# A change to a kernel

A Trainium2 kernel in raw Bass. Each change is traced through the code before it is run; then its result is given, and at the end why.

## The inputs

From the reference program:

~~~python
D_MODEL = 1024
BATCH = 1
SEQ = 512
DEPTH = 1
CHUNK = 64
Q_BLOCK = 128
D_CONV = D_MODEL // 2
CONV_WIDTH = 31
N_DIFF_HEADS = 4
DIFF_HEAD_DIM = 64
VALUE_HEAD_DIM = 2 * DIFF_HEAD_DIM
D_ATTN = N_DIFF_HEADS * VALUE_HEAD_DIM
D_IN = 2 * D_CONV + 3 * D_ATTN
REL_BUCKETS = 32
REL_MAX_DIST = 128
N_EXPERTS = 32
TOP_K = 4
D_FF = D_MODEL
SWIGLU_LIMIT = 7.0
SWIGLU_ALPHA = 1.702
MOE_BLOCK = 128
EPS = 1e-5
kernel_name = "hybrid_conv_diffattn_moe_block"
_drawn_inputs = setup_inputs
def setup_inputs(seed: int = 0) -> dict:
    key = jax.random.key(seed)
    ks = jax.random.split(key, 21)
    f32 = jnp.float32
    def nrm(k, shape, scale):
        return jax.random.normal(k, shape, f32) * scale
    return {
        "x": nrm(ks[0], (BATCH, SEQ, D_MODEL), 1.0),
        "norm_mix_g": 1.0 + nrm(ks[1], (DEPTH, D_MODEL), 0.02),
        "w_in": nrm(ks[2], (DEPTH, D_MODEL, D_IN), D_MODEL ** -0.5),
        "conv_w": nrm(ks[3], (DEPTH, CONV_WIDTH, D_CONV), CONV_WIDTH ** -0.5),
        "conv_b": nrm(ks[4], (DEPTH, D_CONV), 0.01),
        "conv_ln_g": 1.0 + nrm(ks[5], (DEPTH, D_CONV), 0.02),
        "conv_ln_b": nrm(ks[6], (DEPTH, D_CONV), 0.01),
        "q_norm_g": 1.0 + nrm(ks[7], (DEPTH, 2, DIFF_HEAD_DIM), 0.02),
        "k_norm_g": 1.0 + nrm(ks[8], (DEPTH, 2, DIFF_HEAD_DIM), 0.02),
        "lambda_qk": nrm(ks[9], (DEPTH, 4, DIFF_HEAD_DIM), 0.1),
        "subln_g": 1.0 + nrm(ks[10], (DEPTH, VALUE_HEAD_DIM), 0.02),
        "rel_bias": nrm(ks[11], (REL_BUCKETS, N_DIFF_HEADS), 0.5),
        "w_out": nrm(ks[12], (DEPTH, D_CONV + D_ATTN, D_MODEL), (D_CONV + D_ATTN) ** -0.5),
        "norm_ffn_g": 1.0 + nrm(ks[13], (DEPTH, D_MODEL), 0.02),
        "router_w": nrm(ks[14], (DEPTH, D_MODEL, N_EXPERTS), D_MODEL ** -0.5),
        "router_b": nrm(ks[15], (DEPTH, N_EXPERTS), 0.01),
        "w_gate_up": nrm(ks[16], (DEPTH, N_EXPERTS, D_MODEL, 2 * D_FF), D_MODEL ** -0.5),
        "b_gate_up": nrm(ks[17], (DEPTH, N_EXPERTS, 2 * D_FF), 0.01),
        "w_down": nrm(ks[18], (DEPTH, N_EXPERTS, D_FF, D_MODEL), D_FF ** -0.5),
        "b_down": nrm(ks[19], (DEPTH, N_EXPERTS, D_MODEL), 0.01),
    }
def setup_inputs(seed=0):
    import zlib
    import numpy as np
    out = dict(_drawn_inputs(seed))
    spreads = {}
    factors = {'conv_b': 3.393, 'conv_ln_b': 3.882, 'router_b': 3.047, 'b_gate_up': 8.0, 'b_down': 8.0}
    for name, (base, spread) in spreads.items():
        noise = np.random.default_rng([zlib.crc32(name.encode()), seed]).standard_normal(out[name].shape)
        drawn = base * np.exp(spread * noise) if base else spread * noise
        out[name] = __import__('jax').numpy.asarray(drawn.astype(out[name].dtype))
    for name, factor in factors.items():
        out[name] = (out[name] * factor).astype(out[name].dtype)
    return out
~~~

## The kernel

This version passes the check below. Parts that the changes do not touch are left out, as marked.

~~~python
import math
from contextlib import ExitStack
import concourse.bass as bass
from concourse import mybir
F32 = mybir.dt.float32
F32R = mybir.dt.float32r
I32 = mybir.dt.int32
U32 = mybir.dt.uint32
ALU = mybir.AluOpType
ACT = mybir.ActivationFunctionType
AX = mybir.AxisListType
P = 128
S, D = 512, 1024
T, KT = S // P, D // P
# ... lines 15 to 18 left out
E, TOPK, FF = 32, 4, 1024
# ... lines 20 to 25 left out
ITEMS = E + EXTRA
PLACES = ITEMS + 4
NOWHERE = 1 << 20
REL = S + P
CW = 2048
RING, FRONT_RING, HI = 12, 6, 3
N_FRONT = 14
PER_ITEM = 12
UP, DOWN = 8, 4
# ... lines 35 to 50 left out
def build(nc, x, norm_mix_g, w_in, conv_w, conv_b, conv_ln_g, conv_ln_b, q_norm_g, k_norm_g,
          lambda_qk, subln_g, rel_bias, w_out, norm_ffn_g, router_w, router_b,
          w_gate_up, b_gate_up, w_down, b_down, onehot, out):
    ctx = ExitStack()
    with ctx:
        base = (nc.sbuf_base + 63) // 64 * 64
        def at(name, shape, dt, offset):
            return nc.alloc_sbuf_tensor_at(name, shape, dt, offset=base + offset)
        def sem(name):
            return ctx.enter_context(nc.semaphore(name))
        ring = at("ring", [P, RING, CW], F32, 0)
        wlo = at("wlo", [P, RING, CW], F32R, 0)
        whi = at("whi", [P, HI, CW], F32R, RING * CW * 4)
        c0 = (RING + HI) * CW * 4
        ident = at("ident", [P, P], F32, c0)
        ident_r = at("ident_r", [P, P], F32R, c0 + 512)
# ... lines 67 to 75 stand in the diff
        row_e = at("row_e", [P, E], F32, c0 + 5376)
        cw_sb = at("cw_sb", [P, 4, TAPS], F32, c0 + 5504)
        vecs = at("vecs", [P, 40], F32, c0 + 6016)
        thr = vecs[:, 28:29]
# ... lines 80 to 84 left out
        stat = at("stat", [P, 48], F32, c0 + 6176)
# ... lines 86 to 88 left out
        item_e = at("item_e", [P, PLACES], F32, c0 + 6368)
        item_e_i = at("item_e_i", [1, PLACES], I32, c0 + 6592)
        item_row_i = at("item_row_i", [1, PLACES], I32, c0 + 6816)
# ... lines 92 to 94 left out
        r0 = c0 + 7168
# ... lines 96 to 110 left out
        h1 = at("h1", [P, T, D], F32, r0)
# ... lines 112 to 135 left out
        lg = at("lg", [P, T, E], F32, k0)
        onehj = at("onehj", [P, 2, TOPK, E], F32, c0 + 3072)
        prod = at("prod", [P, TOPK, E], F32, k0 + 1024)
# ... lines 139 to 141 left out
        dest = at("dest", [P, T, TOPK], I32, k0 + 3456)
        payload = at("payload", [P, T, TOPK, 2], I32, k0 + 3520)
# ... lines 144 to 146 left out
        e96 = at("e96", [96, P], F32, r0 + 28672)
        r96 = at("r96", [96, P], F32, r0 + 29184)
        xg = at("xg", [P, D], F32, r0 + 16384)
        xT_hi = at("xT_hi", [P, KT, P], F32R, r0 + 20480)
        xT_lo = at("xT_lo", [P, KT, P], F32R, r0 + 24576)
        aT_hi = at("aT_hi", [P, KT, P], F32R, r0 + 28672)
        aT_lo = at("aT_lo", [P, KT, P], F32R, r0 + 32768)
# ... lines 154 to 163 stand in the diff
        bias_rows = nc.dram_tensor("bias_rows", [H, P * REL], F32).ap()
        hn_rows = nc.dram_tensor("hn_rows", [S, D], F32).ap()
        slot_table = nc.dram_tensor("slot_table", [E * S, 2], I32).ap()
        x_loaded = [sem(f"x_loaded{t}") for t in range(T)]
        slot_loaded = [sem(f"slot_loaded{s}") for s in range(RING)]
        tab_loaded, gmix_loaded, small_loaded = sem("tab_loaded"), sem("gmix_loaded"), sem("small_loaded")
        g_ffn_loaded, braw_loaded = sem("g_ffn_loaded"), sem("braw_loaded")
        bias_stored, bias_loaded = sem("bias_stored"), sem("bias_loaded")
        table_filled, hn_stored = sem("table_filled"), sem("hn_stored")
        consts, cast_step, dve_step, act_step = sem("consts"), sem("cast_step"), sem("dve_step"), sem("act_step")
        ss1_done, xs_done, xT_done, uhi_done, u_ready = (
            sem("ss1_done"), sem("xs_done"), sem("xT_done"), sem("uhi_done"), sem("u_ready"))
        tab_ready, brow_done, brow_evac, bias_masked, bhi_done, bias_split = (
            sem("tab_ready"), sem("brow_done"), sem("brow_evac"), sem("bias_masked"), sem("bhi_done"),
            sem("bias_split"))
        lam_sum, lam_exp = sem("lam_sum"), sem("lam_exp")
        hi_ready, lo_ready, chunk_used = sem("hi_ready"), sem("lo_ready"), sem("chunk_used")
        a_evac, g_sig, conv_in, conv_dve, conv_pool = (
            sem("a_evac"), sem("g_sig"), sem("conv_in"), sem("conv_dve"), sem("conv_pool"))
        cw_turned, cw_ready, products = sem("cw_turned"), sem("cw_ready"), sem("products")
        qk_evac, v_evac, qk_std, qk_scaled = sem("qk_evac"), sem("v_evac"), sem("qk_std"), sem("qk_scaled")
        qkT_done, qT_evac, kT_evac = sem("qkT_done"), sem("qT_evac"), sem("kT_evac")
        scores_done, max_ready, exp_done, pd_ready = (
            sem("scores_done"), sem("max_ready"), sem("exp_done"), sem("pd_ready"))
        pdT_done, pdT_evac, pv_done, o_evac, o_std, o_scaled = (
            sem("pdT_done"), sem("pdT_evac"), sem("pv_done"), sem("o_evac"), sem("o_std"), sem("o_scaled"))
        oT_done, oT_hi, mix_attn, tile_done, h1_conv = (
            sem("oT_done"), sem("oT_hi"), sem("mix_attn"), sem("tile_done"), sem("h1_conv"))
        mean_done, centred, squared, var_done, std_done, normed, silu_done, conv_hi, mix_conv = (
            sem("mean_done"), sem("centred"), sem("squared"), sem("var_done"), sem("std_done"),
            sem("normed"), sem("silu_done"), sem("conv_hi"), sem("mix_conv"))
        out_done, h1_done, payload_made = sem("out_done"), sem("h1_done"), sem("payload_made")
        ss2_done, hn_ready, hnT_done, hnT_evac, logits_done = (
            sem("ss2_done"), sem("hn_ready"), sem("hnT_done"), sem("hnT_evac"), sem("logits_done"))
        top_ready, gate_exp, mask_ready, rank_done, pay_ready, rows_scattered = (
            sem("top_ready"), sem("gate_exp"), sem("mask_ready"), sem("rank_done"), sem("pay_ready"),
            sem("rows_scattered"))
        e96_ready, count_done, flag_ready, prefix_done, tables_ready, items_done, items_ready = (
            sem("e96_ready"), sem("count_done"), sem("flag_ready"), sem("prefix_done"), sem("tables_ready"),
            sem("items_done"), sem("items_ready"))
        bhl_hi, bhl_ready = sem("bhl_hi"), sem("bhl_ready")
        first_slots = [sem(f"first_slots{n}") for n in range(4)]
        xg_cleared, next_slots, xg_loaded, move_step, gates_ready, y_scattered, y_free = (
# ... lines 207 to 217 stand in the diff
        SPLIT_TAP = 25
        POOL_TAPS = [(3, w) for w in range(1, TAPS)] + [(2, w) for w in range(SPLIT_TAP, TAPS)]
        dve_taps = [(c, w) for w in range(SPLIT_TAP) for c in (2, 0)]
        rest = [(0, w) for w in range(SPLIT_TAP, TAPS)]
# ... lines 222 to 234 left out
        def chunk(body, number):
            return body * PER_ITEM + number + N_FRONT
# ... lines 237 to 242 left out
        def _(sp):
            for t in range(T):
                sp.dma_start(h1[:, t, :], x[t * P:(t + 1) * P, :]).then_inc(x_loaded[t], 16)
            for c in range(N_FRONT):
# ... lines 247 to 252 left out
                if c >= FRONT_RING:
                    sp.wait_ge(chunk_used, c - FRONT_RING + 1)
# ... lines 255 to 270 left out
            for m in range(2 * UP + DOWN):
                if m == PER_ITEM - 3:
                    sp.wait_ge(hn_stored, 16 * T)
                if m == PER_ITEM - 1:
                    sp.wait_ge(xg_loaded, 16)
                if m >= PER_ITEM:
                    sp.wait_ge(chunk_used, chunk(0, m) - PER_ITEM + 1)
                elif m >= FRONT_RING:
                    last = max(c for c in range(N_FRONT) if c % FRONT_RING == slot(m))
                    sp.wait_ge(chunk_used, last + 1)
# ... lines 281 to 285 left out
            last = sp.value_load(last_item_i[0:1, 0:1], min_val=E - 1, max_val=ITEMS - 1)
            with sp.Fori(1, last) as b:
                e_next = sp.value_load(item_e_i[0:1, bass.ds(b + 1, 1)], min_val=0, max_val=E - 1)
                e_this = sp.value_load(item_e_i[0:1, bass.ds(b, 1)], min_val=0, max_val=E - 1)
                for k in range(UP):
                    sp.wait_ge(chunk_used, chunk(b, UP + k) - PER_ITEM + 1)
# ... lines 292 to 294 left out
                for j in range(DOWN):
                    n = 2 * UP + j
                    sp.wait_ge(chunk_used, chunk(b, n) - PER_ITEM + 1)
# ... lines 298 to 301 left out
            for j in range(DOWN):
                sp.wait_ge(chunk_used, chunk(last, UP + j) - PER_ITEM + 1)
# ... lines 304 to 307 left out
        def _(pool):
            n = 0
            def const(ins):
                nonlocal n
                n += 1
                ins.then_inc(consts, 1)
                pool.wait_ge(consts, n)
            const(nc.gpsimd.memset(ident[:, :], 0.0))
            const(nc.gpsimd.memset(tri[:, :], 1.0))
            const(nc.gpsimd.affine_select(out=ident[:, :], in_=ident[:, :], compare_op=ALU.not_equal,
                                          fill=1.0, base=0, pattern=[[-1, P]], channel_multiplier=1))
            const(nc.gpsimd.affine_select(out=tri[:, :], in_=tri[:, :], compare_op=ALU.is_gt,
                                          fill=0.0, base=0, pattern=[[1, P]], channel_multiplier=-1))
            const(nc.gpsimd.memset(eps, EPS))
            const(nc.gpsimd.memset(u_pad[:, :, 0:PAD], 0.0))
            const(nc.gpsimd.memset(inv_dc[:, :], 1.0 / DC))
            const(nc.gpsimd.memset(ones[:, :], 1.0))
            const(nc.gpsimd.memset(no_token[:, :, 0:1], NOWHERE))
            const(nc.gpsimd.memset(no_token[:, :, 1:2], 0))
            for b in range(3):
                const(nc.gpsimd.memset(thr[b * E:(b + 1) * E], float(P * (b + 1))))
            const(nc.gpsimd.iota(iota_e[:, :], pattern=[[1, E]], base=0, channel_multiplier=0,
                                 allow_small_or_imprecise_dtypes=True))
            const(nc.gpsimd.iota(row_e[:, :], pattern=[[S, E]], base=0, channel_multiplier=0,
                                 allow_small_or_imprecise_dtypes=True))
# ... lines 333 to 338 stand in the diff
            smalls = 0
            def small(dst, src):
                nonlocal smalls
                smalls += 1
# ... lines 343 to 358 left out
            nc.gpsimd.tensor_scalar(acc[:, 3, :], u_pad[:, 3, 0:S], cw_sb[:, 3, 0:1], cb[:, 3:4], ALU.mult,
                                    ALU.add).then_inc(conv_pool, 1)
            for n, (c, w) in enumerate(POOL_TAPS, 1):
# ... lines 362 to 365 left out
                nc.gpsimd.tensor_tensor(acc[:, c, :], acc[:, c, :], conv_tmp[:, n % 4, :],
                                        ALU.add).then_inc(conv_pool, 1)
# ... lines 368 to 370 left out
            pool.wait_ge(chunk_used, N_FRONT)
# ... lines 372 to 378 left out
            for t in range(T):
                pool.wait_ge(pay_ready, t + 1)
# ... lines 381 to 387 left out
            pool.wait_ge(rows_scattered, 16 * T * TOPK)
            last_token = pool.to_reg(S - 1)
            def gather(n, place):
                if isinstance(n, int) and n == 0:
                    pool.wait_ge(hn_stored, 16 * T)
# ... lines 393 to 400 left out
            def scatter(n, place):
                pool.wait_ge(y_ready, n + 1)
                pool.sem_inc(pool_passed, 1)
                pool.indirect_dma_start(
                    out=out, out_offset=bass.IndirectOffsetOnAxis(ap=slots[:, place, 0:1], axis=0),
                    in_=y_sb[:, :], in_offset=None, bounds_check=last_token,
                    oob_is_err=False, compute_op=ALU.add).then_inc(y_scattered, 16)
# ... lines 408 to 425 left out
            load_first_slots(0)
            pool.wait_ge(first_slots[0], 16)
            pool.sem_inc(gates_ready, 1)
# ... lines 429 to 434 stand in the diff
            pool.wait_ge(first_slots[3], 16)
            pool.wait_ge(out_stored, 16 * T)
            pool.wait_ge(items_ready, 1)
            last = pool.value_load(last_item_i[0:1, 0:1], min_val=E - 1, max_val=ITEMS - 1)
            with pool.Fori(1, last) as b:
                row_after = pool.value_load(item_row_i[0:1, bass.ds(b + 4, 1)], min_val=0, max_val=E * S - P)
# ... lines 441 to 446 left out
                pool.dma_start(slots[:, 4, :], slot_table[bass.ds(row_after, P), :]).then_inc(next_slots, 16)
            before_last = pool.value_load(last_item_i[0:1, 1:2], min_val=E - 2, max_val=ITEMS - 2)
            scatter(before_last, 0)
            scatter(last, 1)
            pool.wait_ge(next_slots, last * 16)
            pool.sem_inc(pool_passed, 1)
        @block.scalar
        def _(act):
# ... lines 455 to 459 left out
            for t in range(T):
                act.wait_ge(x_loaded[t], 16)
                nc.scalar.activation(xs[:, t, :], h1[:, t, :], ACT.Square, accum_out=ss1[:, t:t + 1]).then_inc(act_step, 1)
            act.wait_ge(act_step, T)
            nc.scalar.activation(rstd1[:, :], ss1[:, :], ACT.Sqrt, bias=eps, scale=1.0 / D).then_inc(ss1_done, 1)
            for h in range(H):
                act.wait_ge(brow_done, h + 1)
                nc.scalar.activation(rows_st[:, h, 0:512], bank(h), ACT.Copy).then_inc(brow_evac, 1)
                nc.scalar.activation(rows_st[:, h, 512:REL], bank(4 + h)[:, 0:REL - 512], ACT.Copy).then_inc(brow_evac, 1)
            def hi_front(c):
                act.wait_ge(slot_loaded[c % FRONT_RING], 16 * (c // FRONT_RING + 1))
                if c >= HI:
                    act.wait_ge(chunk_used, c - HI + 1)
                nc.scalar.activation(whi[:, c % HI, :], ring[:, c % FRONT_RING, :], ACT.Copy).then_inc(hi_ready, 1)
            hi_front(0)
            act.wait_ge(gmix_loaded, 16)
            for k in range(KT):
                act.wait_ge(xT_done, k + 1)
                nc.scalar.activation(uT_hi[:, k, :], bank(k), ACT.Copy, scale=gmix[:, k:k + 1]).then_inc(uhi_done, 1)
            hi_front(1)
            hi_front(2)
            nc.scalar.activation(ident_r[:, :], ident[:, :], ACT.Copy).then_inc(cast_step, 1)
            act.wait_ge(bias_masked, 1)
            nc.scalar.activation(bias_hi[:, :, :], bias_raw[:, :, :], ACT.Copy).then_inc(bhi_done, 1)
            hi_front(3)
            act.wait_ge(chunk_used, 2)
            for c in range(4):
                nc.scalar.activation(u_pad[:, c, PAD:PAD + S], bank(c), ACT.Copy).then_inc(a_evac, 1)
            hi_front(4)
            hi_front(5)
            act.wait_ge(chunk_used, 4)
# ... lines 491 to 511 left out
            def qk_out(which, tok, first_bank, used):
                act.wait_ge(chunk_used, used)
                for t in range(T):
# ... lines 515 to 518 left out
                    nc.scalar.activation(tok[:, t, :], bank(first_bank + t), ACT.Copy).then_inc(qk_evac, 1)
# ... lines 520 to 535 left out
            for h in range(H):
                act.wait_ge(qkT_done, h + 1)
                nc.scalar.activation(qT[:, h, :], bank(4 + h), ACT.Copy, scale=qg).then_inc(qT_evac, 1)
            act.wait_ge(chunk_used, 10)
            for t in range(T):
                nc.scalar.activation(v_tok[:, t, :], bank(t), ACT.Copy).then_inc(v_evac, 1)
# ... lines 542 to 553 left out
            def o_out(qb):
                act.wait_ge(pv_done, H * (qb + 1))
                nc.scalar.activation(o_tok[:, qb, :], bank(6), ACT.Copy).then_inc(o_evac, 1)
# ... lines 557 to 566 left out
            def silu():
# ... lines 568 to 572 left out
                nc.scalar.activation(uT_hi[:, 0:4, :], ln_tmp[:, :, :], ACT.Copy).then_inc(conv_hi, 1)
            beside = {SQUARE: square_centred, DEVIATION: deviation, SILU: silu, HI13: lambda: hi_front(13)}
            exps(0)
            for i in range(len(units)):
# ... lines 577 to 586 left out
                nc.scalar.activation(pdT[:, i % 2, 0:(qb + 1) * P], bank(4 + i % 2)[:, 0:(qb + 1) * P],
                                     ACT.Copy).then_inc(pdT_evac, 1)
# ... lines 589 to 600 left out
            for t in range(T):
                act.wait_ge(oT_done, t + 1)
                nc.scalar.activation(uT_hi[:, 4:8, t * P:(t + 1) * P], bank(t).rearrange("p (h c) -> p h c", h=H),
                                     ACT.Copy, scale=sg).then_inc(oT_hi, 1)
            def root(t):
                act.wait_ge(h1_done, t + 1)
                nc.scalar.activation(hn[:, t, :], h1[:, t, :], ACT.Square, accum_out=ss2[:, t:t + 1]).then_inc(act_step, 1)
                act.wait_ge(act_step, T + t + 1)
                nc.scalar.activation(rstd2[:, t:t + 1], ss2[:, t:t + 1], ACT.Sqrt, bias=eps, scale=1.0 / D).then_inc(ss2_done, 1)
            def turned(t):
                act.wait_ge(hnT_done, t + 1)
                if t >= 2:
# ... lines 613 to 619 stand in the diff
                act.wait_ge(top_ready, t + 1)
                nc.scalar.activation(gates[:, t, 0:4], top8[:, t, 0:4], ACT.Exp, bias=gates[:, t, 4:5],
                                     accum_out=gates[:, t, 5:6]).then_inc(gate_exp, 1)
            root(0)
# ... lines 624 to 633 left out
            turned(3)
            store(2)
            store(3)
            act.wait_ge(chunk_used, N_FRONT)
# ... lines 638 to 645 stand in the diff
                act.wait_ge(chunk_used, chunk(body, number) - HI + 1)
                nc.scalar.activation(whi[:, hi_of(number), :], ring[:, slot(number), :], ACT.Copy).then_inc(hi_ready, 1)
            def xgT_out(n):
                for half in range(2):
                    act.wait_ge(xgT_done, 2 * n + half + 1)
                    nc.scalar.activation(xT_hi[:, half * 4:half * 4 + 4, :], bank(6 + half), ACT.Copy).then_inc(xgT_hi, 1)
            def sigmoid(n):
                act.wait_ge(gate_ready, n + 1)
                if not (isinstance(n, int) and n == 0):
                    act.wait_ge(act_ready, n)
                nc.scalar.activation(sig[:, :], gate[:, :], ACT.Sigmoid, scale=ALPHA).then_inc(sig_ready, 1)
            def aT_out(n):
# ... lines 658 to 665 stand in the diff
                                     scale=slots[:, place, 1:2].bitcast(F32)).then_inc(y_ready, 1)
            def body(b, first=False):
# ... lines 668 to 674 stand in the diff
                for j in range(3):
                    hi_item(b, 2 * UP + j)
                xgT_out(b + 2)
                sigmoid(b + 1)
                hi_item(b, 2 * UP + 3)
# ... lines 680 to 693 stand in the diff
            with act.Fori(1, last) as b:
                body(b)
            before_last = act.value_load(last_item_i[0:1, 1:2], min_val=E - 2, max_val=ITEMS - 2)
# ... lines 697 to 706 stand in the diff
            def link(ins):
                nonlocal steps
                steps += 1
                ins.then_inc(dve_step, 1)
                dve.wait_ge(dve_step, steps)
            TT = nc.vector.tensor_tensor
# ... lines 713 to 716 left out
            for h in range(H):
                TS(tab_b[:, h, :], tab[:, h:h + 1].to_broadcast([BUCKETS, P]), 1.0 / SCALE, None, ALU.mult).then_inc(tab_ready, 1)
            dve.wait_ge(ss1_done, 1)
            link(nc.vector.reciprocal(rstd1[:, :], rstd1[:, :]))
            for t in range(T):
                TS(xs[:, t, :], h1[:, t, :], rstd1[:, t:t + 1], None, ALU.mult).then_inc(xs_done, 1)
# ... lines 723 to 727 left out
            for k in range(KT):
                dve.wait_ge(uhi_done, k + 1)
                STT(out=uT_lo[:, k, :], in0=bank(k), scalar=gmix[:, k:k + 1], in1=uT_hi[:, k, :].bitcast(F32),
                    op0=ALU.mult, op1=ALU.subtract).then_inc(u_ready, 1)
# ... lines 732 to 735 left out
            nc.vector.tensor_reduce(out=lam2[:, :], in_=lprod[:, :, :], axis=AX.X, op=ALU.add).then_inc(lam_sum, 1)
# ... lines 737 to 742 left out
            TT(bias_lo[:, :, :], bias_raw[:, :, :], bias_hi[:, :, :].bitcast(F32), ALU.subtract).then_inc(bias_split, 1)
# ... lines 744 to 748 left out
            TT(u_pad[:, :, PAD:], u_pad[:, :, PAD:], sig_g[:, :, :], ALU.mult).then_inc(conv_in, 1)
            tap = 0
            def conv(count):
                nonlocal tap
                for c, w in dve_taps[tap:tap + count]:
# ... lines 754 to 757 left out
                    if w == 0:
                        TS(acc[:, c, :], u_pad[:, c, 0:S], cw_sb[:, c, 0:1], cb[:, c:c + 1], ALU.mult,
                           ALU.add).then_inc(conv_dve, 1)
                    else:
                        dve.wait_ge(conv_dve, dve_taps.index((c, w - 1)) + 1)
                        STT(out=acc[:, c, :], in0=u_pad[:, c, w:w + S], scalar=cw_sb[:, c, w:w + 1],
                            in1=acc[:, c, :], op0=ALU.mult, op1=ALU.add).then_inc(conv_dve, 1)
                    tap += 1
            def qk_scale(which, tok):
# ... lines 767 to 769 left out
                TT(v, v, qk_rstd[:, which, :].unsqueeze(2).to_broadcast([P, T * 2 * H, DH]),
                   ALU.mult).then_inc(qk_scaled, 1)
# ... lines 772 to 784 left out
            for h in range(H):
                dve.wait_ge(qkT_done, H + h + 1)
                TS(kT[:, h, :], bank(4 + h), kg, None, ALU.mult).then_inc(kT_evac, 1)
# ... lines 788 to 791 left out
            def row_max(i):
# ... lines 793 to 795 left out
                link(nc.vector.tensor_reduce(
                    out=att[:, i % 2, 0:2],
                    in_=bank(2 * (i % 2), 2).rearrange("p (m k) -> p m k", m=2)[:, :, 0:nk],
                    axis=AX.X, op=ALU.max))
                TS(att[:, i % 2, 2:4], att[:, i % 2, 0:2], -SCALE, None, ALU.mult).then_inc(max_ready, 1)
            def difference(i):
# ... lines 802 to 811 left out
                STT(out=pd[:, i % 2, 0:nk], in0=prob[:, i % 2, 0, 0:nk], scalar=att[:, i % 2, 6:7],
                    in1=pd[:, i % 2, 0:nk], op0=ALU.mult, op1=ALU.add).then_inc(pd_ready, 1)
            def centre():
                dve.wait_ge(mean_done, 1)
                TT(acc[:, :, :], acc[:, :, :], bank(7).unsqueeze(1).to_broadcast([P, 4, S]), ALU.subtract).then_inc(centred, 1)
            def norm():
# ... lines 818 to 820 left out
                TT(acc[:, :, :], acc[:, :, :], std[:, :].unsqueeze(1).to_broadcast([P, 4, S]), ALU.mult).then_inc(normed, 1)
            def conv_lo():
                dve.wait_ge(conv_hi, 1)
                TT(uT_lo[:, 0:4, :], ln_tmp[:, :, :], uT_hi[:, 0:4, :].bitcast(F32), ALU.subtract).then_inc(mix_conv, 1)
            def add_tile(j):
# ... lines 826 to 828 left out
                else:
                    dve.wait_ge(chunk_used, 10 + n + 1)
                cols = slice(n * 512, (n + 1) * 512)
                TT(h1[:, t, cols], bank(7), h1[:, t, cols], ALU.add).then_inc(h1_conv, 1)
# ... lines 833 to 848 left out
            for t in range(T):
                v = o_tok[:, t, :].rearrange("p (h d) -> p h d", d=DV)
                TT(v, v, rstdo[:, t * H:(t + 1) * H].unsqueeze(2).to_broadcast([P, H, DV]), ALU.mult).then_inc(o_scaled, 1)
            add_tile(2 * T - 2)
            for t in range(T):
                cols = slice(t * P, (t + 1) * P)
                dve.wait_ge(oT_hi, t + 1)
                STT(out=uT_lo[:, 4:8, cols], in0=bank(t).rearrange("p (h c) -> p h c", h=H), scalar=sg,
                    in1=uT_hi[:, 4:8, cols].bitcast(F32), op0=ALU.mult, op1=ALU.subtract).then_inc(mix_attn, 1)
            lo_front(13)
            add_tile(2 * T - 1)
            def add_rest(t):
                if t < T - 1:
                    dve.wait_ge(out_done, t + 1)
                else:
                    dve.wait_ge(chunk_used, N_FRONT)
                if t == 0:
                    dve.wait_ge(h1_conv, 2 * T)
                TT(h1[:, t, :], bank(4 + 2 * (t % 2), 2), h1[:, t, :], ALU.add).then_inc(h1_done, 1)
            def normalise(t):
# ... lines 869 to 872 left out
                STT(out=hn[:, t, :], in0=h1[:, t, :], scalar=rstd2[:, t:t + 1], in1=g_ffn[:, :],
                    op0=ALU.mult, op1=ALU.mult).then_inc(hn_ready, 1)
            def choose(t):
# ... lines 876 to 879 left out
                TS(gates[:, t, 4:5], top8[:, t, 0:1], -1.0, None, ALU.mult).then_inc(top_ready, 1)
                link(nc.vector.max_index(out=idx8[:, :], in_max=top8[:, t, :], in_values=lg[:, t, :]))
                link(COPY(gates[:, t, 8:12], idx8[:, 0:4]))
                link(TT(ones_of, iota_e[:, :].unsqueeze(1).to_broadcast([P, TOPK, E]),
                        gates[:, t, 8:12].unsqueeze(2).to_broadcast([P, TOPK, E]), ALU.is_equal))
                link(nc.vector.tensor_reduce(out=mask[:, t, 0, :], in_=ones_of.rearrange("p j e -> p e j"),
                                             axis=AX.X, op=ALU.add))
                COPY(mask[:, t, 1:3, :], mask[:, t, 0:1, :].to_broadcast([P, 2, E])).then_inc(mask_ready, 1)
            def place(t):
                dve.wait_ge(rank_done, t + 1)
                link(TT(pos[:, :], bank(RANKS[t])[:, 0:E], row_e[:, :], ALU.add))
                link(TT(prod[:, :, :], onehj[:, t % 2], pos[:, :].unsqueeze(1).to_broadcast([P, TOPK, E]), ALU.mult))
                link(nc.vector.tensor_reduce(out=gates[:, t, 12:16], in_=prod[:, :, :], axis=AX.X, op=ALU.add))
                link(COPY(dest[:, t, :], gates[:, t, 12:16]))
                dve.wait_ge(gate_exp, t + 1)
                link(nc.vector.reciprocal(gates[:, t, 6:7], gates[:, t, 5:6]))
# ... lines 896 to 901 stand in the diff
            normalise(1)
            add_rest(2)
            normalise(2)
            choose(0)
# ... lines 906 to 913 stand in the diff
            place(3)
            dve.wait_ge(count_done, 1)
            link(TT(f96[0:96, 20:21], bank(5)[0:96, 128:129], thr[0:96], ALU.is_gt))
            link(TS(f96[0:96, 0:1], f96[0:96, 20:21], 1.0, None, ALU.mult))
            nc.vector.memset(item_e[:, ITEMS:PLACES], 0.0).then_inc(flag_ready, 1)
            dve.wait_ge(prefix_done, 1)
            link(COPY(f96[0:96, 1:2], bank(6)[0:96, 128:129]))
            TS(f96[0:96, 4:20], iota_e[0:96, 0:16], f96[0:96, 1:2], f96[0:96, 0:1], ALU.is_equal,
               ALU.mult).then_inc(tables_ready, 1)
            COPY(item_e[:, 0:E], iota_e[:, :]).then_inc(tables_ready, 1)
            dve.wait_ge(items_done, 1)
            COPY(item_e[:, E:ITEMS], bank(0)[:, 128:144]).then_inc(tables_ready, 1)
            COPY(item_row_i[0:1, 0:E], row_e[0:1, :]).then_inc(tables_ready, 1)
            COPY(item_row_i[0:1, E:ITEMS], bank(0)[0:1, 160:176]).then_inc(tables_ready, 1)
            nc.vector.memset(item_row_i[0:1, ITEMS:PLACES], 0).then_inc(tables_ready, 1)
            for i in range(2):
                TS(last_item_i[0:1, i:i + 1], bank(0)[0:1, 208:209], float(E - 1 - i), None, ALU.add).then_inc(tables_ready, 1)
# ... lines 931 to 936 stand in the diff
                   ALU.subtract).then_inc(lo_ready, 1)
            def split_xgT(n):
                for half in range(2):
                    dve.wait_ge(xgT_hi, 2 * n + half + 1)
                    TT(xT_lo[:, half * 4:half * 4 + 4, :], bank(6 + half).rearrange("p (k c) -> p k c", k=4),
                       xT_hi[:, half * 4:half * 4 + 4, :].bitcast(F32), ALU.subtract).then_inc(xgT_ready, 1)
            def split_aT(n):
                for half in range(2):
                    dve.wait_ge(aT_hi_done, 2 * n + half + 1)
                    TT(aT_lo[:, half * 4:half * 4 + 4, :], bank(6 + half).rearrange("p (k c) -> p k c", k=4),
                       aT_hi[:, half * 4:half * 4 + 4, :].bitcast(F32), ALU.subtract).then_inc(aT_ready, 1)
# ... lines 948 to 954 stand in the diff
                if not (isinstance(n, int) and n == 0):
                    dve.wait_ge(act_ready, n)
                    dve.wait_ge(sig_ready, n)
# ... lines 958 to 960 left out
            def lin_gate(n):
                dve.wait_ge(gate_ready, n + 1)
                dve.wait_ge(lin_ready, n + 1)
                STT(out=lin[:, :], in0=lin[:, :], scalar=1.0, in1=gate[:, :], op0=ALU.add,
                    op1=ALU.mult).then_inc(prod_ready, 1)
            def act_out(n):
                dve.wait_ge(prod_ready, n + 1)
                dve.wait_ge(sig_ready, n + 1)
                if not (isinstance(n, int) and n == 0):
                    dve.wait_ge(aT_done, 2 * n)
                TT(act_sb[:, :], lin[:, :], sig[:, :], ALU.mult).then_inc(act_ready, 1)
            def body(b, first=False):
                if not first:
                    lo_item(b, UP + 0)
                lin_gate(b)
                if not first:
                    lo_item(b, UP + 1)
                act_out(b)
# ... lines 979 to 985 stand in the diff
                lo_item(b, 2 * UP + 0)
                lo_item(b, 2 * UP + 1)
                clip(b + 1)
# ... lines 989 to 992 left out
            pick(0, sel_up, sel_up_ready, None)
            for k in range(UP):
                lo_item(0, k)
                if k == 1:
                    dve.wait_ge(bhl_hi, 1)
                    TT(b_hl[E:2 * E, :], b_raw[E:2 * E, :], b_hl[E:2 * E, :].bitcast(F32),
                       ALU.subtract).then_inc(bhl_ready, 1)
                if k == FIRST_HI - 1:
                    split_xgT(0)
# ... lines 1002 to 1007 stand in the diff
            last = dve.value_load(last_item_i[0:1, 0:1], min_val=E - 1, max_val=ITEMS - 1)
            with dve.Fori(1, last) as b:
                body(b)
            lin_gate(last)
            act_out(last)
# ... lines 1013 to 1019 stand in the diff
        def _(pe):
            MM = nc.tensor.matmul
            def split_mm(o, s_hi, s_lo, m_hi, m_lo, first, last):
                MM(o, s_hi, m_hi, start=first, stop=False)
                MM(o, s_lo, m_hi, start=False, stop=False)
                return MM(o, s_hi, m_lo, start=False, stop=last)
            pe.wait_ge(consts, consts_total[0])
            pe.wait_ge(tab_ready, H)
            for h in range(H):
                MM(bank(h), tab_b[:, h, :], oneh[:, 0:512], start=True, stop=True)
                MM(bank(4 + h)[:, 0:REL - 512], tab_b[:, h, :], oneh[:, 512:REL], start=True, stop=True).then_inc(brow_done, 1)
            for k in range(KT):
# ... lines 1032 to 1047 left out
            for c in range(10):
# ... lines 1049 to 1073 left out
                ins.then_inc(chunk_used, 1)
                if c == 0:
                    pe.wait_ge(u_ready, KT)
# ... lines 1077 to 1111 left out
            def half_rows(o, c, t, done):
                n, kh = W_OUT[c - 10]
                W_hi, W_lo = whi[:, c % HI, :], wlo[:, c % FRONT_RING, :]
                for kk in range(4):
                    k, cols, wk = 4 * kh + kk, slice(t * P, (t + 1) * P), slice(kk * 512, (kk + 1) * 512)
                    ins = split_mm(o, uT_hi[:, k, cols], uT_lo[:, k, cols], W_hi[:, wk], W_lo[:, wk],
                                   first=(kk == 0), last=(kk == 3))
# ... lines 1119 to 1192 left out
            def ranks(t):
# ... lines 1194 to 1199 left out
                MM(bank(RANKS[t])[:, 0:E], tri[:, :], mask[:, t, 0, :], start=(t == 0), stop=True).then_inc(rank_done, 1)
# ... lines 1201 to 1216 left out
            for t in range(T):
                ins = MM(bank(5)[0:96, 128:129], mask[:, t, :, :].rearrange("p r e -> p (r e)"), ones[:, 0:1],
                         start=(t == 0), stop=(t == T - 1))
            ins.then_inc(count_done, 1)
            pe.wait_ge(flag_ready, 1)
            MM(bank(6)[0:96, 128:129], tri[0:96, 0:96], f96[0:96, 0:1], start=True, stop=True).then_inc(prefix_done, 1)
            pe.wait_ge(tables_ready, 2)
            pe.wait_ge(e96_ready, 6)
# ... lines 1225 to 1230 stand in the diff
                    if n == 1:
                        pe.wait_ge(xgT_ready, 2)
                else:
                    pe.wait_ge(aT_ready, 2 * (n - 1))
                for half in range(2):
                    for k in range(4):
                        ins = nc.tensor.transpose(bank(6 + half)[:, k * P:(k + 1) * P],
                                                  xg[:, (half * 4 + k) * P:(half * 4 + k + 1) * P], ident[:, :])
                    ins.then_inc(xgT_done, 1)
            def transpose_act(n):
                pe.wait_ge(act_ready, n + 1)
                pe.wait_ge(xgT_ready, 2 * (n + 2))
                for half in range(2):
                    for k in range(4):
                        ins = nc.tensor.transpose(bank(6 + half)[:, k * P:(k + 1) * P],
                                                  act_sb[:, (half * 4 + k) * P:(half * 4 + k + 1) * P], ident[:, :])
                    ins.then_inc(aT_done, 1)
            def use_up(body, number, k):
                pe.wait_ge(lo_ready, chunk(body, number) + 1)
                W_hi, W_lo = whi[:, hi_of(number), :], wlo[:, slot(number), :]
                for o in range(4):
                    cols = slice(o * 512, (o + 1) * 512)
                    ins = split_mm(bank(o), xT_hi[:, k, :], xT_lo[:, k, :], W_hi[:, cols], W_lo[:, cols],
                                   first=(k == 0), last=False)
                ins.then_inc(chunk_used, 1)
            def bias_up(n):
                pe.wait_ge(sel_up_ready, n + 1)
# ... lines 1258 to 1263 stand in the diff
                for kk in range(2):
                    k = 2 * j + kk
# ... lines 1266 to 1279 stand in the diff
                        pe.wait_ge(lin_ready, b + 1)
                    if k == 6:
                        transpose_act(b)
                    use_up(b, UP + k, k)
                bias_up(b + 1)
                transpose_xg(b + 2)
                pe.wait_ge(aT_ready, 2 * (b + 1))
                if not first:
# ... lines 1288 to 1301 stand in the diff
            last = pe.value_load(last_item_i[0:1, 0:1], min_val=E - 1, max_val=ITEMS - 1)
            with pe.Fori(1, last) as b:
                body(b)
            transpose_act(last)
            pe.wait_ge(aT_ready, 2 * (last + 1))
# ... lines 1307 to 1313 stand in the diff
def kernel(**inputs):
    import numpy as np
    import concourse.bacc as bacc
    from concourse.bass_utils import run_bass_kernel_spmd
# ... lines 1318 to 1327 left out
    args.append(nc.dram_tensor("out", (S, D), F32, kind="ExternalOutput").ap())
# ... lines 1329 to 1331 left out
~~~

## The check

Each version is built for the chip and then run in the instruction-level simulator with its race detector on. The run must end, and the outputs must be finite and agree with the reference within bounds. A version can fail by a data race, a semaphore race, a deadlock, NaN or inf, wrong values, a read of memory that it has not written, or a refusal by the build. The simulator fills memory that was never written with NaN and refuses most reads of bytes that still belong to an earlier tile.

## Change 1, to the kernel above

~~~diff
--- before.py
+++ after.py
@@ -67,9 +67,8 @@
         tri = at("tri", [P, P], F32, c0 + 1024)
         inv_dc = at("inv_dc", [P, P], F32, c0 + 1536)
         ones = at("ones", [P, P], F32, c0 + 2048)
-        expert_of = at("expert_of", [2 * E, P], F32, c0 + 2560)
-        sel_up = at("sel_up", [2 * E, P], F32R, c0 + 3072)
-        sel_dn = at("sel_dn", [2 * E, P], F32R, c0 + 3584)
+        expert_of = at("expert_of", [P, P], F32, c0 + 2560)
+        sel_up = at("sel_up", [P, P], F32R, c0 + 3072)
         rw = at("rw", [P, KT, E], F32, c0 + 4096)
         rb = at("rb", [P, E], F32, c0 + 5120)
         iota_e = at("iota_e", [P, E], F32, c0 + 5248)
@@ -154,10 +153,12 @@
         gate = at("gate", [P, FF], F32, r0 + 36864)
         lin = at("lin", [P, FF], F32, r0 + 40960)
         sig = at("sig", [P, FF], F32, r0 + 45056)
-        b_raw = at("b_raw", [2 * E, 3 * D], F32, r0 + 36864)
+        b_raw = at("b_raw", [2 * E, 2 * FF], F32, r0 + 36864)
+        b_dn = at("b_dn", [E, D], F32, r0 + 36864 + 8192)
         act_sb = at("act_sb", [P, FF], F32, r0 + 49152)
         y_sb = at("y_sb", [P, D], F32, r0 + 53248)
-        b_hl = at("b_hl", [2 * E, 3 * D], F32R, r0 + 57856)
+        b_hl = at("b_hl", [P, 2 * FF], F32R, r0 + 57856)
+        gateT = at("gateT", [E, T, P], F32, r0 + 66048)
         psum = ctx.enter_context(nc.psum_tensor("psum", [P, 8 * 512], F32))
         def bank(i, n=1):
             return psum[:, i * 512:(i + n) * 512]
@@ -207,11 +208,14 @@
             sem("xg_cleared"), sem("next_slots"), sem("xg_loaded"), sem("move_step"), sem("gates_ready"),
             sem("y_scattered"), sem("y_free"))
         xgT_done, xgT_hi, xgT_ready = sem("xgT_done"), sem("xgT_hi"), sem("xgT_ready")
-        sel_up_ready, sel_dn_ready, up_done = sem("sel_up_ready"), sem("sel_dn_ready"), sem("up_done")
+        sel_up_ready, up_done = sem("sel_up_ready"), sem("up_done")
         gate_ready, lin_ready, sig_ready, prod_ready, act_ready = (
             sem("gate_ready"), sem("lin_ready"), sem("sig_ready"), sem("prod_ready"), sem("act_ready"))
-        aT_done, aT_hi_done, aT_ready, down_done, y_ready = (
-            sem("aT_done"), sem("aT_hi_done"), sem("aT_ready"), sem("down_done"), sem("y_ready"))
+        aT_done, aT_hi_done, aT_ready, y_ready = (
+            sem("aT_done"), sem("aT_hi_done"), sem("aT_ready"), sem("y_ready"))
+        gd_ready, gdT_done, gdT_evac, bias_dn_done, bias_dn_added, bhl_pad = (
+            sem("gd_ready"), sem("gdT_done"), sem("gdT_evac"), sem("bias_dn_done"), sem("bias_dn_added"),
+            sem("bhl_pad"))
         pool_passed = sem("pool_passed")
         out_stored = sem("out_stored")
         W_OUT = [(0, 0), (1, 0), (0, 1), (1, 1)]
@@ -333,6 +337,7 @@
             for b in range(2):
                 const(nc.gpsimd.iota(expert_of[b * E:(b + 1) * E, :], pattern=[[0, P]], base=0,
                                      channel_multiplier=1, allow_small_or_imprecise_dtypes=True))
+            const(nc.gpsimd.memset(expert_of[2 * E:P, :], -1.0))
             consts_total[0] = n
             pool.dma_start(slot_table.rearrange("(p r) c -> p (r c)", p=P),
                            no_token[:, :, :].rearrange("p r c -> p (r c)")).then_inc(table_filled, 16)
@@ -429,6 +434,7 @@
             gather(0, 0)
             for n in range(1, 5):
                 load_first_slots(n)
+            nc.gpsimd.memset(b_hl[2 * E:P, :].bitcast(F32), 0.0).then_inc(bhl_pad, 1)
             for n in range(1, 3):
                 pool.wait_ge(first_slots[n], 16)
                 gather(n, n)
@@ -613,7 +619,6 @@
                     act.wait_ge(logits_done, t - 1)
                 nc.scalar.activation(hnT[:, t % 2, :], bank(0, 2), ACT.Copy).then_inc(hnT_evac, 1)
             def store(t):
-                act.dma_start(out[t * P:(t + 1) * P, :], h1[:, t, :]).then_inc(out_stored, 16)
                 act.wait_ge(hn_ready, t + 1)
                 act.dma_start(hn_rows[t * P:(t + 1) * P, :], hn[:, t, :]).then_inc(hn_stored, 16)
             def gates_exp(t):
@@ -638,8 +643,8 @@
             gates_exp(1)
             gates_exp(2)
             for part in range(2):
-                act.dma_start(b_raw[part * E:(part + 1) * E, 0:2 * FF], b_gate_up).then_inc(braw_loaded, 16)
-                act.dma_start(b_raw[part * E:(part + 1) * E, 2 * FF:3 * FF], b_down).then_inc(braw_loaded, 16)
+                act.dma_start(b_raw[part * E:(part + 1) * E, :], b_gate_up).then_inc(braw_loaded, 16)
+            act.dma_start(b_dn[:, :], b_down).then_inc(braw_loaded, 16)
             gates_exp(3)
             def hi_item(body, number):
                 act.wait_ge(slot_loaded[slot(number)], loads(body, number))
@@ -658,8 +663,8 @@
                 for half in range(2):
                     act.wait_ge(aT_done, 2 * n + half + 1)
                     nc.scalar.activation(aT_hi[:, half * 4:half * 4 + 4, :], bank(6 + half), ACT.Copy).then_inc(aT_hi_done, 1)
-            def y_out(n, place=0):
-                act.wait_ge(down_done, n + 1)
+            def y_out(n, used, place=0):
+                act.wait_ge(chunk_used, used)
                 act.wait_ge(gates_ready, n + 1 - place)
                 act.wait_ge(y_free, n + 1)
                 nc.scalar.activation(y_sb[:, :], bank(4, 2), ACT.Copy,
@@ -668,7 +673,7 @@
                 for k in range(2 if first else 0, 3):
                     hi_item(b, UP + k)
                 if not first:
-                    y_out(b - 1)
+                    y_out(b - 1, chunk(b - 1, 2 * UP + DOWN))
                 for k in range(3, UP):
                     hi_item(b, UP + k)
                 aT_out(b)
@@ -680,14 +685,21 @@
             for k in range(UP):
                 hi_item(0, k)
                 if k == 1:
-                    act.wait_ge(braw_loaded, 64)
-                    nc.scalar.activation(b_hl[:, :], b_raw[:, :], ACT.Copy).then_inc(bhl_hi, 1)
+                    act.wait_ge(braw_loaded, 48)
+                    act.wait_ge(hn_stored, 16 * T)
+                    nc.scalar.activation(b_hl[0:2 * E, :], b_raw[:, :], ACT.Copy).then_inc(bhl_hi, 1)
+                    act.wait_ge(gdT_done, 1)
+                    nc.scalar.activation(gateT[:, :, :], bank(7)[0:E, :].rearrange("p (t c) -> p t c", t=T),
+                                         ACT.Copy).then_inc(gdT_evac, 1)
                 if k == FIRST_HI - 1:
                     xgT_out(0)
             hi_item(0, UP + 0)
             hi_item(0, UP + 1)
+            sigmoid(0)
+            for t in range(T):
+                act.wait_ge(bias_dn_added, t + 1)
+                act.dma_start(out[t * P:(t + 1) * P, :], h1[:, t, :]).then_inc(out_stored, 16)
             xgT_out(1)
-            sigmoid(0)
             body(0, first=True)
             act.wait_ge(items_ready, 1)
             last = act.value_load(last_item_i[0:1, 0:1], min_val=E - 1, max_val=ITEMS - 1)
@@ -697,10 +709,10 @@
             for j in range(2):
                 hi_item(last, UP + j)
             aT_out(last)
-            y_out(before_last)
+            y_out(before_last, chunk(before_last, 2 * UP + DOWN))
             hi_item(last, UP + 2)
             hi_item(last, UP + 3)
-            y_out(last, 1)
+            y_out(last, chunk(last, UP + DOWN), 1)
         @block.vector
         def _(dve):
             steps = 0
@@ -896,6 +908,13 @@
                 if t == 0:
                     dve.wait_ge(payload_made, 1)
                 TS(payload[:, t, :, 1].bitcast(F32), gates[:, t, 0:4], gates[:, t, 6:7], None, ALU.mult).then_inc(pay_ready, 1)
+            def dense_gates(t):
+                dve.wait_ge(pay_ready, t + 1)
+                link(TT(prod[:, :, :], onehj[:, t % 2],
+                        payload[:, t, :, 1].bitcast(F32).unsqueeze(2).to_broadcast([P, TOPK, E]), ALU.mult))
+                nc.vector.tensor_reduce(out=lg[:, t, :], in_=prod[:, :, :].rearrange("p j e -> p e j"),
+                                        axis=AX.X, op=ALU.add).then_inc(gd_ready, 1)
+                dve.wait_ge(gd_ready, t + 1)
             add_rest(0)
             normalise(0)
             add_rest(1)
@@ -906,8 +925,10 @@
             add_rest(3)
             place(0)
             normalise(3)
+            dense_gates(0)
             choose(1)
             place(1)
+            dense_gates(1)
             choose(2)
             place(2)
             choose(3)
@@ -931,6 +952,8 @@
             dve.wait_ge(flag_ready, 1)
             dve.wait_ge(tables_ready, 8)
             COPY(item_e_i[0:1, :], item_e[0:1, :]).then_inc(items_ready, 1)
+            dense_gates(2)
+            dense_gates(3)
             def lo_item(body, number):
                 dve.wait_ge(hi_ready, chunk(body, number) + 1)
                 TT(wlo[:, slot(number), :], ring[:, slot(number), :], whi[:, hi_of(number), :].bitcast(F32),
@@ -948,7 +971,7 @@
             def pick(n, dst, ready, used):
                 if not (isinstance(n, int) and n == 0):
                     dve.wait_ge(used, n)
-                col = item_e[0:2 * E, n:n + 1] if isinstance(n, int) else item_e[0:2 * E, bass.ds(n, 1)]
+                col = item_e[:, n:n + 1] if isinstance(n, int) else item_e[:, bass.ds(n, 1)]
                 TS(dst[:, :], expert_of[:, :], col, None, ALU.is_equal).then_inc(ready, 1)
             def clip(n):
                 dve.wait_ge(up_done, n + 1)
@@ -979,7 +1002,6 @@
                 lo_item(b, UP + 2)
                 lo_item(b, UP + 3)
                 pick(b + 1, sel_up, sel_up_ready, up_done)
-                pick(b, sel_dn, sel_dn_ready, down_done)
                 for k in range(4, UP):
                     lo_item(b, UP + k)
                 split_aT(b)
@@ -1002,6 +1024,9 @@
             dve.wait_ge(bhl_ready, 1)
             lo_item(0, UP + 0)
             clip(0)
+            for t in range(T):
+                dve.wait_ge(bias_dn_done, t + 1)
+                TT(h1[:, t, :], bank(4 + 2 * (t % 2), 2), h1[:, t, :], ALU.add).then_inc(bias_dn_added, 1)
             split_xgT(1)
             lo_item(0, UP + 1)
             body(0, first=True)
@@ -1013,7 +1038,6 @@
             lo_item(last, UP + 0)
             split_aT(last)
             lo_item(last, UP + 1)
-            pick(last, sel_dn, sel_dn_ready, down_done)
             lo_item(last, UP + 2)
             lo_item(last, UP + 3)
         @block.tensor
@@ -1225,6 +1249,10 @@
             MM(bank(0)[:, 128:145], e96[:, :], f96[0:96, 4:21], start=True, stop=True)
             MM(bank(0)[:, 160:177], r96[:, :], f96[0:96, 4:21], start=True, stop=True)
             MM(bank(0)[:, 192:209], ones[0:96, :], f96[0:96, 4:21], start=True, stop=True).then_inc(items_done, 1)
+            pe.wait_ge(gd_ready, T)
+            for t in range(T):
+                ins = nc.tensor.transpose(bank(7)[0:E, t * P:(t + 1) * P], lg[:, t, :], ident[:, :])
+            ins.then_inc(gdT_done, 1)
             def transpose_xg(n):
                 pe.wait_ge(xg_loaded, (n + 1) * 16)
                 if isinstance(n, int) and n < 2:
@@ -1258,6 +1286,13 @@
                 for o in range(4):
                     ins = MM(bank(o), sel_up[:, :], b_hl[:, o * 512:(o + 1) * 512], start=False, stop=True)
                 ins.then_inc(up_done, 1)
+            def bias_down(t):
+                o = 4 + 2 * (t % 2)
+                if t >= 2:
+                    pe.wait_ge(bias_dn_added, t - 1)
+                for n in range(2):
+                    ins = MM(bank(o + n), gateT[:, t, :], b_dn[:, n * 512:(n + 1) * 512], start=True, stop=True)
+                ins.then_inc(bias_dn_done, 1)
             def use_down(body, number, j):
                 pe.wait_ge(lo_ready, chunk(body, number) + 1)
                 W_hi, W_lo = whi[:, hi_of(number), :], wlo[:, slot(number), :]
@@ -1266,14 +1301,8 @@
                     for o in range(2):
                         cols = slice(kk * D + o * 512, kk * D + (o + 1) * 512)
                         ins = split_mm(bank(4 + o), aT_hi[:, k, :], aT_lo[:, k, :], W_hi[:, cols], W_lo[:, cols],
-                                       first=(k == 0), last=False)
+                                       first=(k == 0), last=(k == KT - 1))
                 ins.then_inc(chunk_used, 1)
-            def bias_down(n):
-                pe.wait_ge(sel_dn_ready, n + 1)
-                for o in range(2):
-                    ins = MM(bank(4 + o), sel_dn[:, :], b_hl[:, 2 * FF + o * 512:2 * FF + (o + 1) * 512],
-                             start=False, stop=True)
-                ins.then_inc(down_done, 1)
             def body(b, first=False):
                 for k in range(UP):
                     if k == 0:
@@ -1288,14 +1317,18 @@
                     pe.wait_ge(y_ready, b)
                 for j in range(DOWN):
                     use_down(b, 2 * UP + j, j)
-                bias_down(b)
             pe.wait_ge(items_ready, 1)
             transpose_xg(0)
             pe.wait_ge(xgT_ready, 2)
             for k in range(UP):
                 use_up(0, k, k)
             pe.wait_ge(bhl_ready, 1)
+            pe.wait_ge(bhl_pad, 1)
             bias_up(0)
+            pe.wait_ge(gdT_evac, 1)
+            for t in range(T):
+                bias_down(t)
+            pe.wait_ge(bias_dn_added, T)
             transpose_xg(1)
             pe.wait_ge(xgT_ready, 4)
             body(0, first=True)
@@ -1307,7 +1340,6 @@
             pe.wait_ge(y_ready, last)
             for j in range(DOWN):
                 use_down(last, UP + j, j)
-            bias_down(last)
 _INS = ["x", "norm_mix_g", "w_in", "conv_w", "conv_b", "conv_ln_g", "conv_ln_b", "q_norm_g", "k_norm_g",
         "lambda_qk", "subln_g", "rel_bias", "w_out", "norm_ffn_g", "router_w", "router_b",
         "w_gate_up", "b_gate_up", "w_down", "b_down"]
~~~

### Trace

1. Hunks in order, no judgement.
- Constants: `expert_of` and `sel_up` grow to 128 partitions; `sel_dn` goes.
- Buffers: `b_raw` shrinks to 8192 B per partition at r0+36864. New `b_dn` [32, 1024] F32 at r0+45056. `b_hl` becomes [128, 2048] at r0+57856. New `gateT` [32, 4, 128] at r0+66048.
- Semaphores: `sel_dn_ready` and `down_done` go; `gd_ready`, `gdT_done`, `gdT_evac`, `bias_dn_done`, `bias_dn_added`, `bhl_pad` come.
- Pool: `expert_of[64:128]` is set to -1, `b_hl[64:128]` to 0.
- ACT: the store of `out` leaves `store(t)`; bias loads now total 48; the `gateT` copy is new; `y_out` waits on `chunk_used`; `sigmoid(0)` moves ahead of the new stores and `xgT_out(1)`.
- DVE: `dense_gates(t)` into `lg`; `pick` on 128 partitions; four adds into `h1`.
- PE: four transposes of `lg` into bank 7; `bias_down(t)` into banks 4 to 7; the last down matmul gets `last=True`; old `bias_down(n)` removed.

2. Space. `b_hl` ends at 57856+8192 = 66048, where `gateT` starts; `gateT` ends at 68096. The old `b_hl` ended at 57856+12288 = 70144, so the region does not grow.

3. `onehj` occupies c0+3072 to c0+4096 and `sel_up` covers its half 0. Does `dense_gates` see the right one-hots? Tiles 0 and 1 are handled before `choose(2)` and `choose(3)` reuse the halves, and tiles 2 and 3 stay in halves 0 and 1 until `dense_gates(2)` and `(3)`. `pick(0, sel_up, ...)` comes later on DVE, after `dve.wait_ge(gd_ready, t + 1)` with t = 3. Closed.

4. Padding rows. `sel_up` rows 64 to 127 compare -1 with an expert number of at least 0, giving 0. `b_hl[2 * E:P]` is zeroed, and PE waits `bhl_pad` before `bias_up(0)`. `item_e` is written on all 128 partitions: `COPY(item_e[:, 0:E], iota_e[:, :])` and the copy from `bank(0)[:, 128:144]`. The memset follows `gather(0, 0)`, which waits `hn_stored`, 64. What previously occupied those upper rows is in left-out lines; no verdict rests on it.

5. `y_out` thresholds. After body 0 the PE count is 14 + 8 + 8 + 4 = 34, and `chunk(0, 20)` = 34. For the tail, after body last-1 it is 12(last-1)+34 = 12·last+22, plus 4 gives 12·last+26 = `chunk(last, 12)`. Both agree. The wait removed with `down_done` is therefore replaced on the last down matmul.

6. Deadlock? PE waits `gd_ready` 4, raised by DVE after `items_ready`. ACT waits `gdT_done`, raised by PE next. PE's `gdT_evac` wait comes after eight `use_up`, which need ACT's `hi_item(0, k)` and not the out stores. ACT's waits on `bias_dn_added` need DVE after `clip(0)`, which needs `up_done` 1, given by `bias_up(0)`. PE's `bias_dn_added` waits of 1 and 2 at t = 2 and 3 are met by DVE tiles 0 and 1. Pool waits `out_stored` 64 only before the loop. No cycle appears.

7. Bank 7 after the gate transposes. PE writes `bank(7)[0:E, t * P:(t + 1) * P]` and raises `gdT_done`. The reader is ACT: `nc.scalar.activation(gateT[:, :, :], bank(7)[0:E, :]...)`. PE's next writer of bank 7 is `transpose_xg(0)`, whose half 1 fills `bank(7)`. What holds it back? PE waits `items_ready` 1, already raised before `dense_gates(2)`, and `xg_loaded` 16, raised by Pool's gather. Under `n < 2` the only other wait is for `n == 1`. `gdT_evac` is waited for only after `bias_up(0)`, far below. So PE may overwrite partitions 0 to 31 of bank 7 with transposed `xg` before or during ACT's read.

8. Could an indirect edge order the two? The gather that raises `xg_loaded` depends on `hn_stored` and on `first_slots[0]`; neither follows ACT's `gateT` copy. The ACT copy itself stands after `hi_item(0, 0)`, `hi_item(0, 1)`, the wait for 48 and the `b_hl` cast, a long delay. No wait joins it to the PE write. The Trainium skill's PSUM page says two engines on the same bank and quadrant at once collide, and asks for a semaphore guard by bank and quadrant. Here the same bytes are involved too. This is an unordered read and write.

9. Bytes of `b_dn`. 36864 + 8192 = 45056, which is where `sig` starts; both run to 49152, on partitions 0 to 31 in common. Readers: PE's `MM(bank(o + n), gateT[:, t, :], b_dn[...])` for t = 0..3. Writer: ACT's `sigmoid(0)`, moved ahead of the `bias_dn_added` waits. Its wait is `gate_ready` 1, from `clip(0)` after `up_done` 1, which PE raises before any `bias_down`. The preceding `hi_item(0, UP + 1)` needs only `chunk_used` 23-3+1 = 21, below the 22 of the up pass. Nothing orders them.

10. Tracing order there: `bias_down(2)` needs DVE's first `h1` add, which follows `clip(0)` in DVE order, while `sigmoid(0)` may start once `gate_ready` is raised. Tiles 2 and 3 can thus multiply by sigmoid values. A second unordered pair, in SBUF.

11. Remaining places. `bias_down` uses banks 6 and 7 at t = 1 and 3; `transpose_xg(1)` comes after `pe.wait_ge(bias_dn_added, T)`, so that reuse is guarded. The `h1` stores wait for each add, and Pool's scatters wait `out_stored`. The operands of the new matmul are both F32 in SBUF with K = 32 from partition 0, and the output starts a bank: legal.

12. Weighing. Two missing orders stand on printed lines: bank 7 between the ACT copy into `gateT` and `transpose_xg(0)`, met first, and `sig` over `b_dn`. Both would also give wrong numbers, but the race detector should report the unordered accesses first. The forecast is a data race, most likely on PSUM bank 7.

Verdict before the run: it fails with a data race (chance of passing: 3 in 100).

### Result

The version failed with a data race.

~~~text
PsumBankConflict: PSUM bank conflict (core 0): PE WRITE(psum) and the earlier Activation READ(psum) both use PSUM bank 7, partitions 0-31, and nothing orders them: the earlier instruction is Activation instruction #276 and engine PE is only synchronized with Activation instructions through #272.
Prior Instruction I-1248 : ACT Activation wait:S[gdT_done]>=1 out=[dt.float32@gateT_135_set:[[512, 32], [1, 512]]] in=[dt.float32@psum_set+3584:[[4096, 32], [1, 512]], 0, 1, 0] func=ActivationFunctionType.Copy  update:S[gdT_evac]++1
Current Instruction I-3649 :  PE Matmult out=[dt.float32@psum_set+3584:[[4096, 128], [1, 128]]] in=[dt.float32@ident_52_set:[[128, 128], [1, 128]], dt.float32@xg_122_set+512:[[1024, 128], [1, 128]]] start_tensor_calc=True stop_tensor_calc=True is_transpose=True tile_size=(128, 128) tile_position=(0, 0) 
~~~

## Trying a fix

Step 7 found this: Activation #276 is the `gateT` copy from bank 7, partitions 0-31, and I-3649 is `transpose_xg(0)`, with PE synchronized only through #272. Bank 4's next writer already follows `gdT_evac`, so the gates move there; step 9's `sigmoid(0)` moves below the `bias_dn_added` waits.

~~~diff
--- before.py
+++ after.py
@@ -690,5 +690,5 @@
                     nc.scalar.activation(b_hl[0:2 * E, :], b_raw[:, :], ACT.Copy).then_inc(bhl_hi, 1)
                     act.wait_ge(gdT_done, 1)
-                    nc.scalar.activation(gateT[:, :, :], bank(7)[0:E, :].rearrange("p (t c) -> p t c", t=T),
+                    nc.scalar.activation(gateT[:, :, :], bank(4)[0:E, :].rearrange("p (t c) -> p t c", t=T),
                                          ACT.Copy).then_inc(gdT_evac, 1)
                 if k == FIRST_HI - 1:
@@ -696,9 +696,9 @@
             hi_item(0, UP + 0)
             hi_item(0, UP + 1)
-            sigmoid(0)
             for t in range(T):
                 act.wait_ge(bias_dn_added, t + 1)
                 act.dma_start(out[t * P:(t + 1) * P, :], h1[:, t, :]).then_inc(out_stored, 16)
             xgT_out(1)
+            sigmoid(0)
             body(0, first=True)
             act.wait_ge(items_ready, 1)
@@ -1252,5 +1252,5 @@
             pe.wait_ge(gd_ready, T)
             for t in range(T):
-                ins = nc.tensor.transpose(bank(7)[0:E, t * P:(t + 1) * P], lg[:, t, :], ident[:, :])
+                ins = nc.tensor.transpose(bank(4)[0:E, t * P:(t + 1) * P], lg[:, t, :], ident[:, :])
             ins.then_inc(gdT_done, 1)
             def transpose_xg(n):
~~~

Bank 4 stays unwritten until `bias_down(0)`, which follows `pe.wait_ge(gdT_evac, 1)`; DVE's earlier reads precede `gd_ready` 4. `bias_dn_added` 4 puts every read of `b_dn` before `sigmoid(0)`. No count or space changes, and no new wait can close a cycle. The remaining risk is a left-out use of bank 4, or a fault in the longer lives of `lg` and `b_hl` hidden so far. A pass is likely. Chance of passing: 82 in 100.

The patched version passed the check.

The simulator's pass confirms both patched orders together, but neither was tested alone, and the patched version was not run on a chip. It cures the fault and adds no wait. It gives up the moved `sigmoid(0)`, which can no longer overlap `bias_down`. The forecast's "longer lives of `lg` and `b_hl`" holds only for `lg`: `bias_up` already read `b_hl` per item; it gained partitions 64 to 127 and lost the columns of `b_down`.

## Why change 1 failed

The PSUM page of the Trainium skill gives the rule: two engines' accesses to one bank and quadrant need an order. Before the change no gates were transposed into bank 7. The biases lay under `sig` too, but their last read there was the split into `b_hl`, ahead of `bias_up(0)`. On a chip an overlap raises a collision error and can give wrong reads; PE writing first leaves `xg` values in `gateT`.

The trace in hindsight. Step 7 decided it: bank, both accesses and the late `gdT_evac` wait stand on printed lines. Recounted, these hold: 57856 + 8192 = 66048; `chunk(0, 20)` = 34; 12·last + 26 for the tail; 23 - 3 + 1 = 21. Step 8 leans partly on `gather`, whose remaining lines are left out; the message settles that nothing ordered the pair. Step 9 uses `gate_ready` from `clip`, whose lines are partly left out. Its `sig` over `b_dn` overlap is real on the printed offsets, but no run reported it: the check stopped earlier, and the patched version orders `sigmoid(0)` after the last read of `b_dn`. Step 12 goes too far where it says that both pairs "would also give wrong numbers": an unordered pair can give them, but need not in every run, and this run reported only the missing order.

To carry over. When a change adds an access to a PSUM bank, find the accesses of other engines to that bank and quadrant before and after it, and check that a wait, direct or through a chain of waits, orders each pair. A wait that stands only before the use of the copied data does not hold back a write issued earlier.
